# A change to a kernel

A Trainium2 kernel in Tile for eight cores. Each change is traced through the code before it is run; then its result is given, and at the end why.

## The inputs

From the reference program:

~~~python
D_MODEL = 1024
BATCH = 1
SEQ = 256
DEPTH = 4
N_MIXERS = 3
MOBA_HEADS = 8
MOBA_HEAD_DIM = D_MODEL // MOBA_HEADS
MOBA_BLOCK = 256
MOBA_TOPK = 3
MOBA_Q_BLOCK = 64
SCONV_WIDTH = 3
GDN_HEADS = 8
GDN_HEAD_DIM = D_MODEL // GDN_HEADS
GDN_CONV_WIDTH = 4
GDN_CHUNK = 64
FFN_DIM = 2816
FFN_CONV_WIDTH = 3
NORM_EPS = 1e-6
NEG_INF = -1e30
N_MOBA = (DEPTH + 2) // 3
N_SCONV = (DEPTH + 1) // 3
N_GDN = DEPTH // 3
kernel_name = 'hybrid_moba_shortconv_gdn_convffn'
_drawn_inputs = setup_float32
def setup_float32(seed: int = 0) -> dict:
    key = jax.random.key(0)
    ks = jax.random.split(key, 24)
    f32 = jnp.float32
    d = D_MODEL
    def dense(k, shape):
        return jax.random.normal(k, shape, f32) * (shape[-2] ** -0.5)
    def gain(k, shape):
        return 1.0 + 0.02 * jax.random.normal(k, shape, f32)
    def conv(k, shape):
        return jax.random.normal(k, shape, f32) * (shape[-2] ** -0.5)
    dt = jnp.exp(jax.random.uniform(ks[14], (N_GDN, GDN_HEADS), f32, math.log(1e-3), math.log(1e-1)))
    return {
        'x': jax.random.normal(ks[0], (BATCH, SEQ, d), f32),
        'mix_norm': gain(ks[1], (DEPTH, d)),
        'ffn_norm': gain(ks[2], (DEPTH, d)),
        'final_norm': gain(ks[3], (d,)),
        'moba_w_qkv': dense(ks[4], (N_MOBA, d, 3 * d)),
        'moba_w_o': dense(ks[5], (N_MOBA, d, d)),
        'sconv_w_in': dense(ks[6], (N_SCONV, d, 3 * d)),
        'sconv_conv': conv(ks[7], (N_SCONV, SCONV_WIDTH, d)),
        'sconv_w_out': dense(ks[8], (N_SCONV, d, d)),
        'gdn_w_in': dense(ks[9], (N_GDN, d, 4 * d + 2 * GDN_HEADS)),
        'gdn_conv': conv(ks[10], (N_GDN, GDN_CONV_WIDTH, 3 * d)),
        'gdn_a_log': jnp.log(jax.random.uniform(ks[11], (N_GDN, GDN_HEADS), f32, 1.0, 16.0)),
        'gdn_dt_bias': dt + jnp.log(-jnp.expm1(-dt)),
        'gdn_norm': gain(ks[12], (N_GDN, GDN_HEAD_DIM)),
        'gdn_w_o': dense(ks[13], (N_GDN, d, d)),
        'ffn_w_up': dense(ks[15], (DEPTH, d, 2 * FFN_DIM)),
        'ffn_conv': conv(ks[16], (DEPTH, FFN_CONV_WIDTH, 2 * FFN_DIM)),
        'ffn_w_down': dense(ks[17], (DEPTH, FFN_DIM, d)),
    }
def setup_float32(seed=0):
    import zlib
    import numpy as np
    out = dict(_drawn_inputs(seed))
    spreads = {}
    factors = {}
    for name, (base, spread) in spreads.items():
        noise = np.random.default_rng([zlib.crc32(name.encode()), seed]).standard_normal(out[name].shape)
        drawn = base * np.exp(spread * noise) if base else spread * noise
        out[name] = jnp.asarray(drawn.astype(out[name].dtype))
    for name, factor in factors.items():
        out[name] = (out[name] * factor).astype(out[name].dtype)
    return out
def setup_inputs():
    return {k: jnp.asarray(v).astype(jnp.bfloat16) for k, v in setup_float32(0).items()}
~~~

## The kernel

This version passes the check below. Parts that the changes do not touch are left out, as marked.

~~~python
import ml_dtypes
import numpy as np
import concourse.bass as bass
from concourse import mybir
BF = mybir.dt.bfloat16
F32 = mybir.dt.float32
ALU = mybir.AluOpType
AF = mybir.ActivationFunctionType
AX = mybir.AxisListType
D = 1024
SEQ = 256
NP = 2
PT = SEQ // NP
OT = PT // 8
FF = 2816
FS = FF // 8
OFF = (0, 128, 224)
EPS = 1e-6
NEG = -1e30
GROUPS = [list(range(8))]
LC = tuple(float(c) for c in np.polynomial.chebyshev.Chebyshev.interpolate(
    lambda t: np.log1p(t) / np.maximum(t, 1e-12), 4, domain=[0, 1]).convert(kind=np.polynomial.Polynomial).coef)
BIAS = 4.0
CORES = ("core_a", "core_b", "hbm")
def input_shard_spec():
    return {
        "moba_w_o": (None, CORES, None),
        "sconv_w_out": (None, CORES, None),
        "gdn_w_o": (None, CORES, None),
        "ffn_w_down": (None, CORES, None),
    }
def _tables():
    j = np.arange(128)[:, None]
    i = np.arange(128)[None, :]
    b16 = (i // 16 == j // 16) & (i != j)
    t = [np.where(i >= j, 0.0, NEG), np.where(j >= i, 0.0, NEG), b16 * -1.0, b16 * -1.0, (i == j) * 1.0, (i == j) * 1.0]
    for b in (16, 32, 64):
        t.append(((j // b == i // b + 1) & ((i // b) % 2 == 0)) * 1.0)
    return np.stack(t, axis=1).astype(ml_dtypes.bfloat16)
class LZ:
    def __init__(self, k, root, shape, fn, key=None):
        self.k, self.root, self.shape, self.fn, self.key = k, root, tuple(shape), fn, key
    def get(self):
        return self.fn()
    def __getitem__(self, i):
        return LZ(self.k, self.root, np.broadcast_to(np.int8(0), self.shape)[i].shape, lambda: self.fn()[i], self.key)
    def on(self, key):
        return LZ(self.k, self.root, self.shape, self.fn, key)
    def unsqueeze(self, i):
        sh = list(self.shape)
        sh.insert(i, 1)
        return LZ(self.k, self.root, sh, lambda: self.fn().unsqueeze(i), self.key)
    def to_broadcast(self, sh):
        return LZ(self.k, self.root, sh, lambda: self.fn().to_broadcast(sh), self.key)
    def rearrange(self, pat, **kw):
        lhs, rhs = pat.split("->")
        def parse(t):
            out, cur = [], None
            for w in t.replace("(", " ( ").replace(")", " ) ").split():
                if w == "(":
                    cur = []
                elif w == ")":
                    out.append(cur)
                    cur = None
                elif cur is None:
                    out.append([w])
                else:
                    cur.append(w)
            return out
        size = dict(kw)
        for grp, n in zip(parse(lhs), self.shape):
            free = [w for w in grp if w not in size]
            known = 1
            for w in grp:
                known *= size.get(w, 1)
            for w in free:
                size[w] = n // known
        sh = []
        for grp in parse(rhs):
            n = 1
            for w in grp:
                n *= size[w]
            sh.append(n)
        return LZ(self.k, self.root, sh, lambda: self.fn().rearrange(pat, **kw), self.key)
class Root:
    def __init__(self, kind, tag, nbufs, dt):
        self.kind, self.tag, self.nbufs, self.dt = kind, tag, nbufs, dt
        self.ops, self.last_w, self.readers = [], {}, {}
        self.last_any = None
        self.prev = None
class Op:
    def __init__(self, eng, dur, lat, fn, name):
        self.eng, self.dur, self.lat, self.fn, self.name = eng, dur, lat, fn, name
        self.preds, self.succs = {}, []
        self.new = []
        self.xfer = 0.0
        self.roots = []
class Eng:
    def __init__(self, k, name, real):
        self._k, self._n, self._r = k, name, real
    def __getattr__(self, f):
        def call(*a, **kw):
            return self._k.rec(self._n, self._r, f, a, kw)
        return call
class K:
    def __init__(self, tc, ins, outs):
        self.tc, self.nc, self.ins, self.out = tc, tc.nc, ins, outs[0]
        nc = self.nc
        self.n = 0
        self.ops, self.loads = [], []
        self.T, self.V, self.S, self.G = (Eng(self, n, e) for n, e in
                                          (("T", nc.tensor), ("V", nc.vector), ("S", nc.scalar), ("G", nc.gpsimd)))
        self.tagseq = {}
    def mk(self, kind, pool, shape, dt, name, tag, bufs):
        self.n += 1
        nm = f"{name}_{self.n}"
        root = Root(kind, tag, bufs, dt)
        cell = []
        def get():
            if not cell:
                cell.append(getattr(self, pool).tile(list(shape), dt, name=nm, tag=tag, bufs=bufs))
            return cell[0]
        q = self.tagseq.setdefault(tag, [])
        root.prev = q[-1] if q else None
        root.idx = len(q)
        q.append(root)
        return LZ(self, root, shape, get)
    def ps(self, p=None):
        p = self.p if p is None else p
        return self.mk("ps", "psum", [128, 512], F32, "ps", f"ps{p}", 4)
    def psb(self, p=None):
        p = self.p if p is None else p
        return self.mk("ps", "psum", [128, 1024], BF, "psb", f"ps{p}", 4)
    def w(self, shape, dt, tag, bufs=1):
        return self.mk("sb", "work", shape, dt, tag, f"{tag}_{self.p}", bufs)
    def c(self, shape, dt, name, tag=None):
        return self.mk("sb", "const", shape, dt, name, tag or name, 1)
    def link(self, op, reads, writes):
        for z in reads + writes:
            r = z.root
            if op not in r.ops:
                r.ops.append(op)
                op.roots.append(r)
        def dep(o, lat):
            if o is not op:
                op.preds[o] = max(op.preds.get(o, 0.0), lat)
        for z in reads:
            r = z.root
            if z.key is None:
                for o in r.last_w.values():
                    dep(o, o.lat)
            else:
                for kk in (z.key, None):
                    if kk in r.last_w:
                        dep(r.last_w[kk], r.last_w[kk].lat)
        for z in writes:
            r = z.root
            keys = list(set(r.last_w) | set(r.readers)) if z.key is None else [z.key, None]
            for kk in keys:
                if kk in r.last_w:
                    o = r.last_w[kk]
                    dep(o, 0.0 if o.eng == op.eng else o.lat)
                for o in r.readers.get(kk, ()):
                    dep(o, 0.0 if o.eng == op.eng else 0.1)
        for z in reads + writes:
            r = z.root
            if r.kind == "ps":
                o = r.last_any
                if o is not None and o.eng != op.eng:
                    dep(o, o.lat)
        for z in reads + writes:
            if z.root.kind == "ps":
                z.root.last_any = op
        for z in reads:
            z.root.readers.setdefault(z.key, []).append(op)
        for z in writes:
            r = z.root
            if z.key is None:
                r.last_w, r.readers = {None: op}, {}
            else:
                r.last_w[z.key] = op
                r.readers[z.key] = []
    def cost(self, eng, f, out, reads, kw):
        def size(z):
            n = 1
            for v in z.shape[1:]:
                n *= v
            return n
        n = size(out)
        if eng == "T":
            mv = kw.get("rhs", reads[0])
            n = size(mv)
            f32 = mv.root.dt == F32
            return max(0.027, n * 0.00049 + 0.003) * (4 if f32 else 1), 0.19
        ptr = sum(1 for a in ("scalar1", "scalar2", "scalar", "scale", "bias") if isinstance(kw.get(a), LZ))
        psum = any(z.root.kind == "ps" for z in reads)
        n = max([n] + [size(z) for z in reads if f == "tensor_reduce"])
        if eng == "V":
            per = 0.00104
            if f in ("tensor_scalar", "tensor_copy") and not psum and ptr == 0:
                per = 0.0005
            if f == "tensor_tensor_scan":
                per *= 1.9
            return 0.069 + n * per + (0.06 if ptr and n > 4 else 0), 0.14
        if eng == "S":
            return (0.051 if psum else 0.09) + n * 0.00083 + (0.09 if ptr else 0) + (0.093 if "accum_out" in kw else 0), 0.14
        if kw.get("op") is ALU.pow:
            return 0.66 if n > 1 else 0.505, 0.1
        if f == "tensor_tensor":
# ... lines 210 to 212 left out
        return 0.03 + n * 0.0015, 0.1
    def rec(self, eng, real, f, a, kw):
        res = lambda v: v.get() if isinstance(v, LZ) else v
        op = Op(eng, 0, 0, lambda: getattr(real, f)(*[res(v) for v in a], **{k: res(v) for k, v in kw.items()}), f)
        outs = [v for k, v in kw.items() if k in ("out", "accum_out") and isinstance(v, LZ)]
        ins_ = [v for k, v in kw.items() if k not in ("out", "accum_out") and isinstance(v, LZ)]
        if a:
            outs = [a[0]] + outs
            ins_ = [v for v in a[1:] if isinstance(v, LZ)] + ins_
        op.dur, op.lat = self.cost(eng, f, outs[0], ins_, kw)
        op.p = self.p
        self.link(op, ins_, outs)
        self.ops.append(op)
        return op
    def xchg(self, out, send, pattern, us):
        i = self.xi
        self.xi += 1
        def fn():
            cc = self.cc
            o, s = out.get(), send.get()
            inc = cc.remote_dma_broadcast_einops(o, s, remote_sem=cc.sems[i], **pattern)
            cc.wait_inc(cc.sems[i], inc, acquire=[o])
        op = Op("G", 0.09, 0.33, fn, "xchg")
        op.xfer = us
        op.p = self.p
        self.link(op, [send], [out])
        self.ops.append(op)
        return op
    def load(self, out, in_, us, eng="sync"):
        op = Op("SP", 0.05, 0.95, None, "load")
        op.xfer = us
        op.q = eng
        op.fn = lambda: getattr(self.nc, eng).dma_start(out=out.get(), in_=in_)
        self.link(op, [], [out])
        self.loads.append(op)
        return op
    def schedule(self):
        ops = self.ops
        allops = self.loads + ops
        for i, o in enumerate(allops):
            o.i = i
        for o in allops:
            for q in o.preds:
                q.succs.append(o)
        for o in ops:
            o.new = [r for r in o.roots if r.tag in self.tagseq and r.ops[0].name != "load"]
        order, st = [], {o: len(o.succs) for o in allops}
        stack = [o for o in allops if st[o] == 0]
        while stack:
            o = stack.pop()
            order.append(o)
            for q in o.preds:
                st[q] -= 1
                if st[q] == 0:
                    stack.append(q)
        for o in order:
            o.tail = o.dur + (o.xfer + 0.4 if o.name == "xchg" else 0) + max([s.tail + s.preds[o] for s in o.succs], default=0.0)
        for o in self.loads:
            o.start = o.fin = 0.0
        for it in range(4):
            self.simulate()
# ... lines 274 to 276 left out
    def simulate(self):
# ... lines 278 to 280 left out
        dma = 0.0
        for o in self.ops:
            npred[o] = sum(1 for q in o.preds if q.name != "load")
            if npred[o] == 0:
                cand[o.eng].append(o)
        left, done_t = len(self.ops), {}
        rleft = {}
        for o in self.ops + self.loads:
            for r in o.roots:
                if r not in rleft:
                    rleft[r] = len([q for q in r.ops if q.name != "load"])
        freed, alloc = {}, set()
        seq = 0
        tag_alloc = dict.fromkeys(self.tagseq, 0)
        def slot(o):
            t = 0.0
            for r in o.new:
                if r in alloc:
                    continue
                if tag_alloc[r.tag] < r.idx and o.name != "load":
                    if not all(x.ops[0].name == "load" for x in self.tagseq[r.tag][tag_alloc[r.tag]:r.idx]):
                        return None
                if r.idx >= r.nbufs:
                    seqs = self.tagseq[r.tag]
                    fr = sorted(freed[x] for x in seqs[:r.idx] if x in freed)
                    if len(fr) < r.idx - r.nbufs + 1:
                        return None
                    t = max(t, fr[r.idx - r.nbufs])
            return t
        while left:
            best = None
            for e, cs in cand.items():
                els = []
                for o in cs:
                    t = slot(o)
                    if t is None:
                        continue
                    for q, lat in o.preds.items():
                        t = max(t, q.fin + lat)
                    els.append((t, o))
                if not els:
                    continue
                te = max(free[e], min(t for t, _ in els))
                t, o = max(((t, o) for t, o in els if t <= te + 0.06), key=lambda x: x[1].tail + (BIAS if x[1].p == 0 else 0.0))
                ts = max(t, free[e])
                if best is None or ts < best[0]:
                    best = (ts, o)
            assert best is not None, "no instruction can run"
            ts, o = best
            cand[o.eng].remove(o)
            o.start, o.seq = ts, seq
            seq += 1
            free[o.eng] = ts + o.dur
            o.fin = ts + o.dur
            if o.name == "xchg":
                o.ds = max(ts + 0.45, dma)
                dma = o.fin = o.ds + o.xfer
            for r in o.new:
                if r not in alloc:
                    alloc.add(r)
                    tag_alloc[r.tag] = max(tag_alloc[r.tag], r.idx + 1)
            for r in o.roots:
                rleft[r] -= 1
                if rleft[r] == 0:
                    freed[r] = max(q.fin for q in r.ops) + 0.1
            for s in o.succs:
                if s.name == "load":
                    continue
                npred[s] -= 1
                if npred[s] == 0:
                    cand[s.eng].append(s)
            left -= 1
        self.freed = freed
        self.total = max(o.fin for o in self.ops)
    def place(self):
        busy = sorted((o.ds, o.ds + o.xfer) for o in self.ops if o.name == "xchg")
        t = 1.4
        j = 0
        for o in self.loads:
            rel = 0.0
            for r in o.roots:
                if r.idx >= r.nbufs:
                    old = self.tagseq[r.tag][r.idx - r.nbufs]
                    rel = max(rel, self.freed[old] + 0.3)
            for q, lat in o.preds.items():
                if q.name != "load":
                    rel = max(rel, q.fin + lat)
            t = max(t, rel + (1.3 if rel else 0))
            j = 0
            while j < len(busy):
                a, b = busy[j]
                if b <= t:
                    j += 1
                elif a >= t + o.xfer - 0.15:
                    break
                else:
                    t = b
                    j += 1
            o.start, o.fin = t, t + o.xfer
            t = o.fin
    def emit(self):
        evs = [(o.start, 1, o.seq, o) for o in self.ops]
        comp = sorted((o for o in self.ops if o.eng in "TVS"), key=lambda o: o.fin)
        prev = 0.0
        for i, o in enumerate(self.loads):
            want = o.start - 1.3
            a = None
            for c in comp:
                if c.fin > want:
                    break
                a = c
            if want < 3.0 or o.q != "sync":
                a = None
            o.anchor = a
            t = max(prev, want, max([q.fin for q in o.preds if q.name != "load"], default=0.0),
                    max([self.freed[r.prev] for r in o.roots if r.prev is not None and r.idx >= r.nbufs], default=0.0))
            if a is None and want < 3.0:
                t = -1.0
            first = min([s.start for s in o.succs], default=1e9)
            t = min(t, first - 1e-6)
            prev = t
            evs.append((t, 0, i, o))
        evs.sort(key=lambda e: e[:3])
        for t, _, _, o in evs:
            b = o.fn()
            if o.name == "load":
                if o.anchor is not None:
                    self.tc.add_manual_dep(b.ins, o.anchor.b.ins.name, mybir.DependencyInfo(
                        mybir.DependencyClass.Sync, mybir.DependencyReason.DATA), reason="pace weight loads")
            else:
                o.b = b
    def setup(self):
        nc, ins, G = self.nc, self.ins, self.G
        self.p = 0
        self.ident = self.c([128, 128], BF, "ident")
        G.memset(self.ident[:], 0.0)
        G.affine_select(out=self.ident[:], in_=self.ident[:], compare_op=ALU.not_equal, fill=1.0,
                        base=0, pattern=[[-1, 128]], channel_multiplier=1)
        self.mhalf = self.c([128, 2], F32, "mhalf")
        G.memset(self.mhalf[:], -0.5)
        self.identf = self.c([128, 128], F32, "identf")
        G.tensor_copy(out=self.identf[:], in_=self.ident[:])
        self.onesf = self.c([128, 128], F32, "onesf")
        G.memset(self.onesf[:], 1.0)
        self.onec = self.c([128, 2], BF, "onec")
        G.memset(self.onec.on(0)[:, 0:1], 1.0 / 1024.0)
        G.memset(self.onec.on(1)[:, 1:2], 1.0)
        pid = self.pid
        x = ins["x"]
        self.grow = self.c([44, 128], BF, "grow")
        self.growm = self.c([32, 128], BF, "growm")
        self.xrow = [self.c([128, D], BF, f"xrow{p}") for p in range(NP)]
        self.load(self.growm[:], ins["mix_norm"].rearrange("l (c n) -> (l c) n", n=128), 0.05, "scalar")
        self.load(self.xrow[0][:], x[0, 0:PT, :], 0.76)
        self.load(self.xrow[1][:], x[0, PT:2 * PT, :], 0.76, "scalar")
        self.wqkv, self.wo = [None, None], {}
        self.wup, self.wdn = [None] * 4, [None] * 4
        self.load_qkv(0)
        self.xown_r = self.c([32, D], BF, "xownr")
        for p in range(NP):
            self.load(self.xown_r.on(p)[p * OT:(p + 1) * OT, :],
                      x[0].rearrange("(p r t) d -> p (r t) d", p=NP, r=8)[p, bass.ds(pid * OT, OT), :], 0.1)
        self.load(self.grow.on(0)[0:32, :], ins["ffn_norm"].rearrange("l (c n) -> (l c) n", n=128), 0.05)
        self.load(self.grow.on(1)[32:40, :], ins["final_norm"].rearrange("(c n) -> c n", n=128), 0.01)
        self.load(self.grow.on(2)[40:43, :], ins["sconv_conv"][0][:, bass.ds(pid * 128, 128)], 0.01)
        self.load(self.grow.on(3)[43:44, :], ins["gdn_norm"][0:1, :], 0.01)
        slopes = nc.inline_tensor(np.array([[-(2.0 ** -(r + 1))] for r in range(8)], np.float32), name="slopes_tab")
        self.slope = self.c([128, 1], F32, "slope")
        self.load(self.slope[:], slopes[bass.ds(pid, 1), :].to_broadcast([128, 1]), 0.06)
        self.grow2 = self.c([84, 128], BF, "grow2")
        fc = ins["ffn_conv"].rearrange("l k (g n) -> (l k g) n", g=2)
        for j in range(3):
            self.load(self.grow2.on(j)[24 * j:24 * j + 24, :], fc[:, bass.ds(pid * FS + OFF[j], 128)], 0.04)
        gc = ins["gdn_conv"][0].rearrange("k (s n) -> (k s) n", s=3)
        self.load(self.grow2.on(3)[72:84, :], gc[:, bass.ds(pid * 128, 128)], 0.02)
        self.load_wo("moba0", "moba_w_o", 0)
        self.load_ffn(0)
        self.load_sc()
# ... lines 459 to 464 left out
    def load_qkv(self, j):
        self.wqkv[j] = self.c([128, 8, 3, 128], BF, "wqkv")
        src = self.ins["moba_w_qkv"][j].rearrange("(k p) (g n) -> p k g n", p=128, g=3)
        for g in (0, 2, 1):
            for h in range(2):
                self.load(self.wqkv[j].on((g, h))[:, 4 * h:4 * h + 4, g, :], src[:, 4 * h:4 * h + 4, g, bass.ds(self.pid * 128, 128)], 0.73)
    def load_wo(self, key, name, j):
        self.wo[key] = t = self.c([128, D], BF, f"wo_{name}")
        for h in range(2):
            self.load(t.on(h)[:, 512 * h:512 * h + 512], self.ins[name][j][:, 512 * h:512 * h + 512], 0.4)
# ... lines 475 to 487 left out
    def load_sc(self):
        self.wsc = self.c([128, 8, 3, 128], BF, "wsc")
        src = self.ins["sconv_w_in"][0].rearrange("(k p) (g n) -> p k g n", p=128, g=3)
        for g in (1, 2, 0):
            for h in range(2):
                self.load(self.wsc.on((g, h))[:, 4 * h:4 * h + 4, g, :], src[:, 4 * h:4 * h + 4, g, bass.ds(self.pid * 128, 128)], 0.73)
        self.load_wo("sconv", "sconv_w_out", 0)
# ... lines 495 to 513 left out
    def prep(self):
        T, V, G = self.T, self.V, self.G
        self.gT = self.c([128, 76], F32, "gT")
        pt = self.psb(0)
        T.transpose(pt[:, 0:32], self.growm[:], self.ident[0:32, 0:32])
        V.tensor_copy(out=self.gT.on(0)[:, 0:32], in_=pt[:, 0:32])
    def prep2(self):
        T, V, G = self.T, self.V, self.G
        pt = self.psb(0)
        T.transpose(pt[:, 0:44], self.grow[:], self.ident[0:44, 0:44])
        V.tensor_copy(out=self.gT.on(1)[:, 32:76], in_=pt[:, 0:44])
        self.xs = [self.c([128, 8, OT], F32, f"xs{p}") for p in range(NP)]
        pt = self.psb(1)
        for c in range(8):
            T.transpose(pt[:, c * 32:(c + 1) * 32], self.xown_r[:, c * 128:(c + 1) * 128], self.ident[0:32, 0:32])
        ptv = pt[:, 0:256].rearrange("p (c q t) -> p c q t", c=8, q=NP)
        for p in range(NP):
            V.tensor_copy(out=self.xs[p][:], in_=ptv[:, :, p, :])
        self.bias = self.c([128, NP, SEQ], BF, "abias")
        for p in range(NP):
            n = (p + 1) * PT
            self.p = p
            it = self.w([128, SEQ], F32, "pexp")
            G.iota(it[:, 0:n], pattern=[[-1, n]], base=p * PT, channel_multiplier=1, allow_small_or_imprecise_dtypes=True)
            b = self.bias.on(p)[:, p, 0:n]
            G.tensor_scalar(out=b, in0=it[:, 0:n], scalar1=self.slope[:, 0:1], scalar2=None, op0=ALU.mult)
            G.affine_select(out=b, in_=b, compare_op=ALU.is_ge, fill=NEG, base=p * PT, pattern=[[-1, n]], channel_multiplier=1)
    def prep3(self):
        T, V, G = self.T, self.V, self.G
        self.cT = self.c([128, 84], F32, "cT")
        pt = self.psb(0)
        T.transpose(pt[:, 0:84], self.grow2[0:84, :], self.ident[0:84, 0:84])
        V.tensor_copy(out=self.cT[:], in_=pt[:, 0:84])
        self.cTh = self.c([128, 84], F32, "cTh")
# ... lines 548 to 559 left out
        G.tensor_copy(out=self.sel16[:], in_=self.identf[0:OT, 0:OT].unsqueeze(1).to_broadcast([OT, 8, OT]))
    def diag(self, out, col, src):
        self.nd += 1
        if self.nd % 3:
            self.V.tensor_scalar(out=out, in0=self.ident[:], scalar1=src[:, col:col + 1], scalar2=None, op0=ALU.mult)
        else:
            self.S.activation(out=out, in_=self.ident[:], func=AF.Copy, scale=src[:, col:col + 1])
    def diag_ffn(self, l):
        self.dff[l] = self.c([128, 3, 6, 128], BF, f"dff{l % 2}")
        for g in range(2):
            for j in range(3):
                for k in range(3):
                    q = l * 6 + k * 2 + g
                    self.diag(self.dff[l].on((k, g, j))[:, k, g * 3 + j, :], 24 * j + q, self.cTh if g == 0 else self.cT)
    def diag_sc(self):
        self.dsc = self.c([128, 3, 128], BF, "dsc")
        for k in range(3):
            self.diag(self.dsc.on(k)[:, k, :], 72 + k, self.gT.on(1))
    def diag_gd(self):
        self.dgd = self.c([128, 4, 3, 128], BF, "dgd")
        for s in range(3):
            for k in range(4):
                self.diag(self.dgd.on((k, s))[:, k, s, :], 72 + k * 3 + s, self.cTh)
    def slot(self, p):
        i = self.nx[p] % 4
        self.nx[p] += 1
        b = self.xb[p]
        return LZ(self, self.ring(("x", p, i)), [128, 8, 128], lambda: b.get()[:, i])
    def rslot(self, p):
        i = self.nr[p] % 4
        self.nr[p] += 1
        b = self.rb[p]
        return LZ(self, self.ring(("r", p, i)), [128, 8, OT], lambda: b.get()[:, i])
    def ring(self, key):
        return self.rings.setdefault(key, Root("sb", key, 99, BF))
    def gather(self, send, r, us):
        self.xchg(r, send, dict(repeat="R p f -> S p R f"), us)
        return r
    def gbc(self, gi, n):
        g = self.gT.on(0 if gi < 4 else 1)
        return g[:, gi * 8:gi * 8 + 8].unsqueeze(2).to_broadcast([128, 8, n])
    def rsq(self, out, in_, n=1):
        np_ = out.shape[0]
        self.V.tensor_scalar(out=out, in0=in_, scalar1=EPS, scalar2=None, op0=ALU.add)
        self.G.tensor_tensor(out=out, in0=out, in1=self.mhalf[0:np_, 0:n], op=ALU.pow)
    def mm2(self, out, a, b):
        self.T.matmul(out, lhsT=a, rhs=b, start=True, stop=True)
    def first_norm(self, p):
        T, V, S = self.T, self.V, self.S
        xr = self.xrow[p]
        h = self.slot(p)
        for b in range(2):
            pt = self.psb()
            for c in range(4):
                T.transpose(pt[:, c * 128:(c + 1) * 128], xr[:, (4 * b + c) * 128:(4 * b + c + 1) * 128], self.ident[:])
            hv = h.on(b).rearrange("p r (c t) -> p c r t", c=8)
            if b == 0:
# ... lines 617 to 633 left out
    def reduce(self, p, rs, gi, last=False):
        T, V, S = self.T, self.V, self.S
        pr = self.ps()
        for r in range(8):
            T.matmul(pr[:, 0:128], lhsT=self.ident[:], rhs=rs[:, r, :], start=(r == 0), stop=(r == 7))
        xs = self.xs[p]
        x2 = xs[:].rearrange("p c t -> p (c t)")
# ... lines 641 to 664 left out
    def scale(self, out, in_, rb, n):
        self.V.tensor_tensor(out=out, in0=in_.rearrange("p (n t) -> p n t", n=n),
                             in1=rb.rearrange("p r t -> p (r t)").unsqueeze(1).to_broadcast([128, n, PT]), op=ALU.mult)
    def hc(self, h, c):
        return h[:, :, c * OT:(c + 1) * OT]
    def proj_w(self, h, wfun, ntile, out):
        for i in range(ntile):
            for k in range(8):
                self.T.matmul(out(i).rearrange("p (a b) -> p a b", a=8), lhsT=wfun(k, i), rhs=self.hc(h, k),
                              start=(k == 0), stop=(k == 7))
    def out_proj(self, p, lhs, rhs_list):
        send = self.w([128, 8, 128], BF, "ysend")
        for b in range(4):
            py = self.ps()
            for c2 in range(2):
                c = b * 2 + c2
                for j, rhs in enumerate(rhs_list):
                    self.T.matmul(py[:, c2 * 128:(c2 + 1) * 128], lhsT=lhs(j, c), rhs=rhs,
                                  start=(j == 0), stop=(j == len(rhs_list) - 1))
# ... lines 684 to 692 left out
    def ffn(self, l, p, hr):
        h, rb = hr
        V, S, T = self.V, self.S, self.T
        wup, wdn, ub = self.wup[l], self.wdn[l], self.ub[l % 2]
        t0 = 2 + p * PT
        prev = "z" if p == 0 else p - 1
        pc = []
        for g in range(2):
            pg = self.ps()
            self.proj_w(h, lambda k, i: wup.on((g, k // 2))[:, k, g, OFF[i]:OFF[i] + 128], 3, lambda i: pg[:, i * 128:(i + 1) * 128])
            self.scale(ub.on((p, g))[:, 3 * g:3 * g + 3, t0:t0 + PT], pg[:, 0:384], rb, 3)
        for g in range(2):
            o = self.ps()
            pc.append(o)
            for j in range(3):
                for k in range(3):
                    src = ub.on((p, g))[:, g * 3 + j, t0 - 2 + k:t0 - 2 + k + PT]
                    T.matmul(o[:, j * 128:(j + 1) * 128], lhsT=self.dff[l].on((k, g, j))[:, k, g * 3 + j, :],
                             rhs=src, start=(k == 0), stop=(k == 2))
# ... lines 712 to 721 left out
    def extra(self, out, read):
        for o in out.root.ops:
            if o.eng == "T":
                for q in read.root.last_w.get(read.key), :
                    if q is not None and q is not o:
                        o.preds[q] = max(o.preds.get(q, 0.0), q.lat)
                read.root.readers.setdefault(read.key, []).append(o)
    def moba(self, j, p, hr):
        h, rb = hr
        V, S, T = self.V, self.S, self.T
        w = self.wqkv[j]
        order = (0, 2, 1)
        pq = self.ps()
        self.proj_w(h, lambda k, i: w.on((order[i], k // 4))[:, k, order[i], :], 3, lambda i: pq[:, i * 128:(i + 1) * 128])
        kT, v = self.kT[j], self.v[j]
        qv = self.w([128, 2, 128], BF, "q")
# ... lines 738 to 742 left out
        s = self.ps()
        T.matmul(s[:, 0:n], lhsT=self.ident[:], rhs=self.bias.on(p)[:, p, 0:n], start=True, stop=False)
        T.matmul(s[:, 0:n], lhsT=q, rhs=kT[:, 0:n], start=False, stop=True)
        nm = self.w([128, 1], F32, "nm")
        V.tensor_reduce(out=nm[:], in_=s[:, 0:n], axis=AX.X, op=ALU.max, negate=True)
        pe = self.w([128, SEQ], F32, "pexp")
        ls = self.w([128, 1], F32, "ls")
        S.activation(out=pe[:, 0:n], in_=s[:, 0:n], func=AF.Exp, bias=nm[:, 0:1], accum_out=ls[:])
        rl = self.w([128, 1], F32, "rl")
        V.reciprocal(out=rl[:], in_=ls[:])
        pn = self.w([128, SEQ], BF, "pn")
        V.tensor_scalar(out=pn[:, 0:n], in0=pe[:, 0:n], scalar1=rl[:, 0:1], scalar2=None, op0=ALU.mult)
        pv = self.psb()
        T.transpose(pv[:, 0:128], vT, self.ident[:])
        S.activation(out=v.on(p)[:, p, :], in_=pv[:, 0:128], func=AF.Copy)
        pt = self.psb()
        for b in range(p + 1):
            T.transpose(pt[:, b * 128:(b + 1) * 128], pn[:, b * 128:(b + 1) * 128], self.ident[:])
        pT = self.w([128, SEQ], BF, "pT")
        V.tensor_copy(out=pT[:, 0:n], in_=pt[:, 0:n])
# ... lines 763 to 767 left out
        wo = self.wo[f"moba{j}"]
        return self.out_proj(p, lambda _, c: wo.on(c // 4)[:, c * 128:(c + 1) * 128], [o[:]])
    def sconv(self, p, hr):
        h, rb = hr
        V, T = self.V, self.T
        pp = self.ps()
        order = (1, 2, 0)
        self.proj_w(h, lambda k, i: self.wsc.on((order[i], k // 4))[:, k, order[i], :], 3, lambda i: pp[:, i * 128:(i + 1) * 128])
        cxb = self.w([128, 3, 128], BF, "act")
        self.scale(cxb[:], pp[:, 0:384], rb, 3)
        t0 = 2 + p * PT
        V.tensor_tensor(out=self.cx.on(p)[:, t0:t0 + PT], in0=cxb[:, 0, :], in1=cxb[:, 1, :], op=ALU.mult)
        pc = self.ps()
        for k in range(3):
            T.matmul(pc[:, 0:128], lhsT=self.dsc.on(k)[:, k, :], rhs=self.cx.on(p)[:, t0 - 2 + k:t0 - 2 + k + PT], start=(k == 0), stop=(k == 2))
        if p > 0:
            self.extra(pc, self.cx.on(p - 1))
        y = self.w([128, 128], BF, "o")
        V.tensor_tensor(out=y[:], in0=cxb[:, 2, :], in1=pc[:, 0:128], op=ALU.mult)
        wo = self.wo["sconv"]
        return self.out_proj(p, lambda _, c: wo.on(c // 4)[:, c * 128:(c + 1) * 128], [y[:]])
    def gdn_prep(self):
        G = self.G
        self.wbx = self.c([128, 8, 2, 128], BF, "wbx")
        selm = self.c([128, 16, 8], F32, "selm")
        G.tensor_tensor(out=selm[:], in0=self.wba[:].rearrange("p k (g r) -> p (k g) r", g=2),
                        in1=self.oht[:].unsqueeze(1).to_broadcast([128, 16, 8]), op=ALU.mult)
# ... lines 795 to 801 left out
        G.tensor_scalar(out=self.nega[:], in0=self.nega[:], scalar1=-1.0, scalar2=None, op0=ALU.mult)
        self.dtb = self.c([128, 1], F32, "dtb")
        G.tensor_copy(out=self.dtb[:], in_=self.gab.on(1)[:, 1:2])
    def gdn(self, p, hr):
        h, rb = hr
        V, S, T, G = self.V, self.S, self.T, self.G
        tab = self.tab
        pp = self.ps()
        self.proj_w(h, lambda k, i: self.wgd.on((i, k // 4))[:, k, i, :], 4, lambda i: pp[:, i * 128:(i + 1) * 128])
        pgt = self.ps()
        for g in range(2):
            for k in range(8):
                T.matmul(pgt[:, g * 128:(g + 1) * 128].rearrange("p (a b) -> p a b", a=8), lhsT=self.wbx[:, k, g, :],
                         rhs=self.hc(h, k), start=(k == 0), stop=(k == 7))
        t0 = 3 + p * PT
        gb = self.gbuf
        self.scale(gb.on(p)[:, :, t0:t0 + PT], pp[:, 0:384], rb, 3)
        pc = self.ps()
        for i in range(3):
            for k in range(4):
                T.matmul(pc[:, i * 128:(i + 1) * 128], lhsT=self.dgd.on((k, i))[:, k, i, :], rhs=gb.on(p)[:, i, t0 - 3 + k:t0 - 3 + k + PT],
                         start=(k == 0), stop=(k == 3))
        if p > 0:
# ... lines 825 to 835 left out
        zz = self.w([128, 128], F32, "zz")
        V.tensor_scalar(out=zz[:], in0=gl[:, 1, :], scalar1=self.dtb[:, 0:1], scalar2=0.0, op0=ALU.add, op1=ALU.max)
        y = self.w([128, 128], F32, "ylog")
        V.tensor_scalar(out=y[:], in0=u[:], scalar1=LC[4], scalar2=LC[3], op0=ALU.mult, op1=ALU.add)
# ... lines 840 to 849 left out
        V.tensor_tensor_scan(out=gc[:], data0=self.onesf[:], data1=zz[:], initial=0.0, op0=ALU.mult, op1=ALU.add)
        cols = self.w([128, 4], F32, "cols")
        cgc, cbe, ceg, cbg = (cols.on(i)[:, i:i + 1] for i in range(4))
        jk = self.w([128, 2, 128], F32, "jk")
        V.scalar_tensor_tensor(out=jk.on(0)[:, 0, :], in0=gc[:], scalar=1.0, in1=self.identf[:], op0=ALU.mult, op1=ALU.mult, accum_out=cgc)
# ... lines 855 to 861 left out
        G.tensor_tensor(out=db.on(0)[:, 0, :], in0=dec.on(0)[:, 0, :], in1=beta[:], op=ALU.mult)
# ... lines 863 to 873 left out
        self.rsq(rn[:], pn[:, 0:2], 2)
        ptr = self.psb()
        for i in range(3):
            T.transpose(ptr[:, i * 128:(i + 1) * 128], qs[:, i * 128:(i + 1) * 128], self.ident[:])
        qkt = self.w([128, 2, 128], BF, "qkt")
        V.tensor_scalar(out=qkt.on(0)[:, 0, :], in0=ptr[:, 0:128], scalar1=rn[:, 0:1], scalar2=128.0 ** -0.5, op0=ALU.mult, op1=ALU.mult)
        V.tensor_scalar(out=qkt.on(1)[:, 1, :], in0=ptr[:, 128:256], scalar1=rn[:, 1:2], scalar2=None, op0=ALU.mult)
        vbt = self.w([128, 128], BF, "vbt")
        V.tensor_scalar(out=vbt[:], in0=ptr[:, 256:384], scalar1=cbe, scalar2=None, op0=ALU.mult)
        pqk = self.psb()
        T.transpose(pqk[:, 0:128], qkt.on(0)[:, 0, :], self.ident[:])
        T.transpose(pqk[:, 128:256], qkt.on(1)[:, 1, :], self.ident[:])
        qk = self.w([128, 256], BF, "qk")
        V.tensor_copy(out=qk[:], in_=pqk[:, 0:256])
# ... lines 888 to 891 left out
        NN = self.w([128, 2, 128], F32, "NN")
# ... lines 893 to 895 left out
        Q = self.w([128, 2, 128], F32, "Q", 2)
        V.tensor_tensor(out=Q[:], in0=NN[:], in1=tab[:, 2:4, :], op=ALU.mult)
        P = self.w([128, 2, 128], F32, "P", 2)
        G.tensor_tensor(out=P[:], in0=Q[:], in1=tab[:, 4:6, :], op=ALU.add)
        ot = self.w([128, 3, 128], F32, "OT")
        G.tensor_tensor(out=ot[:], in0=NN[:, 1:2, :].to_broadcast([128, 3, 128]), in1=tab[:, 6:9, :], op=ALU.mult)
        for s in range(3):
# ... lines 903 to 905 left out
            Q = self.w([128, 2, 128], F32, "Q", 2)
# ... lines 907 to 912 left out
            P = P2
        for s in range(3):
            px = self.ps()
            self.mm2(px[:, 0:128], ot[:, s, :], P[:, 0, :])
            X = self.w([128, 128], F32, "X")
# ... lines 918 to 920 left out
            if s < 2:
# ... lines 922 to 924 left out
                P = P2
            else:
                TT = self.w([128, 128], BF, "TT")
# ... lines 928 to 931 left out
        G.tensor_scalar(out=gz[:], in0=gz[:], scalar1=self.gT.on(1)[:, 75:76], scalar2=0.5, op0=ALU.mult, op1=ALU.mult)
# ... lines 933 to 946 left out
        else:
# ... lines 948 to 959 left out
            pu = self.ps()
            T.matmul(pu[:, 0:128], lhsT=TT[:], rhs=vbt[:], start=True, stop=False)
            T.matmul(pu[:, 0:128], lhsT=wT[:], rhs=self.S1[:], start=False, stop=True)
            V.tensor_copy(out=vn[:], in_=pu[:, 0:128])
            po = self.ps()
            T.matmul(po[:, 0:128], lhsT=qd[:], rhs=self.S1[:], start=True, stop=False)
            T.matmul(po[:, 0:128], lhsT=at[:], rhs=vn[:], start=False, stop=True)
        ssj = self.w([128, 128], F32, "X")
        so = self.w([128, 1], F32, "so")
# ... lines 969 to 971 left out
        V.tensor_scalar(out=og[:], in0=po[:, 0:128], scalar1=so[:, 0:1], scalar2=None, op0=ALU.mult)
        pt = self.psb()
        T.transpose(pt[:, 0:128], og[:], self.ident[:])
        oT = self.w([128, 128], BF, "o")
        V.tensor_tensor(out=oT[:], in0=pt[:, 0:128], in1=gz[:], op=ALU.mult)
        wo = self.wo["gdn"]
        return self.out_proj(p, lambda _, c: wo.on(c // 4)[:, c * 128:(c + 1) * 128], [oT[:]])
    def finish(self, p, xg, rcol):
        pt = self.ps()
        self.mm2(pt[:, 0:128], xg[:].rearrange("p c t -> p (c t)"), self.identf[:])
        s = self.w([128, 128], BF, "hsend")
        self.V.tensor_scalar(out=s[:], in0=pt[:, 0:128], scalar1=rcol[:, 0:1], scalar2=None, op0=ALU.mult)
        return self.gather(s[:], self.slot(p), 0.73)
    def store(self, p, r):
        nc = self.nc
        dst = self.out[0].rearrange("(p r t) (c d) -> p c t r d", p=NP, r=8, c=8)[p]
        for c in range(8):
            (nc.sync if c % 2 else nc.scalar).dma_start(out=dst[c], in_=r.get()[c * OT:(c + 1) * OT])
    def build(self):
        self.setup()
        self.prep()
        self.nd = 0
        self.dff = [None] * 4
        hr = []
        for p in range(NP):
            self.p = p
            hr.append(self.first_norm(p))
        self.prep2()
        self.prep3()
        mix = [lambda p, h: self.moba(0, p, h), self.sconv, self.gdn, lambda p, h: self.moba(1, p, h)]
        def each(f):
            out = []
            for p in range(NP):
                self.p = p
                out.append(f(p))
            return out
        for l in range(4):
            if l == 1:
                self.diag_sc()
            if l == 2:
                self.diag_gd()
                self.gdn_prep()
            rs = each(lambda p: mix[l](p, hr[p]))
            hr = each(lambda p: self.reduce(p, rs[p], 4 + l))
            self.diag_ffn(l)
            rs = each(lambda p: self.ffn(l, p, hr[p]))
            hr = each(lambda p: self.reduce(p, rs[p], l + 1 if l < 3 else 8, last=(l == 3)))
        return each(lambda p: self.finish(p, *hr[p]))
    def run(self):
        tc, nc = self.tc, self.nc
        with tc.sbuf_pool(name="const", bufs=1) as self.const, \
                tc.sbuf_pool(name="work", bufs=1) as self.work, \
                tc.psum_pool(name="psum", bufs=4) as self.psum:
            NX = 8 * 3 * NP
            self.xb = [self.c([128, 4, 8, 128], BF, f"xb{p}") for p in range(NP)]
            self.rb = [self.c([128, 4, 8, OT], F32, f"rb{p}") for p in range(NP)]
            self.rings = {}
            self.nx, self.nr, self.xi = [0, 0], [0, 0], 0
            self.pid = nc.sync.partition_id()
            fin = self.build()
            self.schedule()
            with tc.manual_schedule():
                with tc.collective(replica_groups=GROUPS, shared_outs=[b.get()[:] for b in self.xb + self.rb], sems=NX) as self.cc:
                    self.emit()
                    for p in range(NP):
                        self.store(p, fin[p])
def kernel(tc, ins, outs):
    K(tc, ins, outs).run()
~~~

## The check

Each version is built for the chip and then run in the instruction-level simulator with its race detector on. The run must end, and the outputs must be finite and agree with the reference within bounds. A version can fail by a data race, a semaphore race, a deadlock, NaN or inf, wrong values, a read of memory that it has not written, or a refusal by the build. The simulator fills memory that was never written with NaN and refuses most reads of bytes that still belong to an earlier tile. Tile gives a tile its slot at its first write; tiles of one tag take their slots in the order in which the code first writes them, while other ready work may be reordered; a deadlock over slots is found when the kernel is built. The race detector takes semaphore waits and drains, with what follows from them, as order. Queue order serves between TensorE's matmuls and transposes, except in the row-tile case below; on another engine it does not order a compute instruction's write after an earlier compute instruction's read, whatever the distance. It also counts as data races, when nothing orders them, two engines on one PSUM bank and 32-partition quadrant, reads included; two matmuls from different row tiles of one tiling mode into one bank and quadrant; and two Pool instructions in which different Q7 cores both read or both write the same 16 partitions, the cores being counted from each operand's start partition. A wait on an engine's compute instruction covers its earlier compute instructions. Most reads of SBUF or PSUM bytes last written under another tensor's name are refused, padding included.

## Change 1, to the kernel above

~~~diff
--- before.py
+++ after.py
@@ -21,6 +21,7 @@
 LC = tuple(float(c) for c in np.polynomial.chebyshev.Chebyshev.interpolate(
     lambda t: np.log1p(t) / np.maximum(t, 1e-12), 4, domain=[0, 1]).convert(kind=np.polynomial.Polynomial).coef)
 BIAS = 4.0
+PSB = (4, 3)
 CORES = ("core_a", "core_b", "hbm")
 def input_shard_spec():
     return {
@@ -93,6 +94,7 @@
         self.eng, self.dur, self.lat, self.fn, self.name = eng, dur, lat, fn, name
         self.preds, self.succs = {}, []
         self.new = []
+        self.boost = 0.0
         self.xfer = 0.0
         self.roots = []
 class Eng:
@@ -127,10 +129,10 @@
         return LZ(self, root, shape, get)
     def ps(self, p=None):
         p = self.p if p is None else p
-        return self.mk("ps", "psum", [128, 512], F32, "ps", f"ps{p}", 4)
+        return self.mk("ps", "psum", [128, 512], F32, "ps", f"ps{p}", PSB[p])
     def psb(self, p=None):
         p = self.p if p is None else p
-        return self.mk("ps", "psum", [128, 1024], BF, "psb", f"ps{p}", 4)
+        return self.mk("ps", "psum", [128, 1024], BF, "psb", f"ps{p}", PSB[p])
     def w(self, shape, dt, tag, bufs=1):
         return self.mk("sb", "work", shape, dt, tag, f"{tag}_{self.p}", bufs)
     def c(self, shape, dt, name, tag=None):
@@ -321,7 +323,7 @@
                 if not els:
                     continue
                 te = max(free[e], min(t for t, _ in els))
-                t, o = max(((t, o) for t, o in els if t <= te + 0.06), key=lambda x: x[1].tail + (BIAS if x[1].p == 0 else 0.0))
+                t, o = max(((t, o) for t, o in els if t <= te + 0.06), key=lambda x: x[1].tail + x[1].boost + (BIAS if x[1].p == 0 else 0.0))
                 ts = max(t, free[e])
                 if best is None or ts < best[0]:
                     best = (ts, o)
@@ -378,6 +380,34 @@
                     j += 1
             o.start, o.fin = t, t + o.xfer
             t = o.fin
+    def warm(self):
+        W, COLS, N = 0.853, 900, 256
+        pe = sorted((o for o in self.ops if o.eng == "T"), key=lambda o: o.start)
+        out = []
+        def fn():
+            return self.nc.tensor.matmul(self.scr.get()[:, 0:N], lhsT=self.ident.get()[:], rhs=self.warmrhs.get()[:], start=True, stop=True)
+        end = pe[-1].start
+        t0 = self.warm_after.fin + 0.3
+        gaps, t = [], t0
+        cols = {}
+        for o in pe:
+            if o.start > t + 0.05:
+                gaps.append([t, o.start])
+            t = max(t, o.start + o.dur)
+            cols[int(o.start / W)] = cols.get(int(o.start / W), 0) + o.dur / 0.00051
+        for w in range(int(t0 / W), int(end / W)):
+            need = COLS - cols.get(w, 0)
+            here = [[max(a, w * W), min(b, (w + 1) * W)] for a, b in gaps if a < (w + 1) * W and b > w * W]
+            while need > 0 and here:
+                g = max(here, key=lambda g: g[1] - g[0])
+                if g[1] - g[0] < 0.12:
+                    break
+                op = Op("T", 0.13, 0, fn, "warm")
+                op.start = g[0]
+                out.append((g[0] + 1e-4, op))
+                g[0] += 0.135
+                need -= N
+        return out
     def emit(self):
         evs = [(o.start, 1, o.seq, o) for o in self.ops]
         comp = sorted((o for o in self.ops if o.eng in "TVS"), key=lambda o: o.fin)
@@ -400,11 +430,12 @@
             t = min(t, first - 1e-6)
             prev = t
             evs.append((t, 0, i, o))
+        evs += [(t, 2, i, o) for i, (t, o) in enumerate(self.warm())]
         evs.sort(key=lambda e: e[:3])
         for t, _, _, o in evs:
             b = o.fn()
             if o.name == "load":
-                if o.anchor is not None:
+                if o.anchor is not None and hasattr(o.anchor, "b"):
                     self.tc.add_manual_dep(b.ins, o.anchor.b.ins.name, mybir.DependencyInfo(
                         mybir.DependencyClass.Sync, mybir.DependencyReason.DATA), reason="pace weight loads")
             else:
@@ -416,6 +447,12 @@
         G.memset(self.ident[:], 0.0)
         G.affine_select(out=self.ident[:], in_=self.ident[:], compare_op=ALU.not_equal, fill=1.0,
                         base=0, pattern=[[-1, 128]], channel_multiplier=1)
+        for o in self.ops:
+            o.boost = 1e3
+        self.scr = self.mk("ps", "psum", [128, 512], F32, "scr", "scr", 1)
+        self.warmrhs = self.c([128, 256], BF, "warmrhs")
+        G.memset(self.warmrhs[:], 1.0).boost = 2e3
+        self.warm_after = self.ops[-1]
         self.mhalf = self.c([128, 2], F32, "mhalf")
         G.memset(self.mhalf[:], -0.5)
         self.identf = self.c([128, 128], F32, "identf")
@@ -1021,7 +1058,7 @@
         tc, nc = self.tc, self.nc
         with tc.sbuf_pool(name="const", bufs=1) as self.const, \
                 tc.sbuf_pool(name="work", bufs=1) as self.work, \
-                tc.psum_pool(name="psum", bufs=4) as self.psum:
+                tc.psum_pool(name="psum", bufs=1) as self.psum:
             NX = 8 * 3 * NP
             self.xb = [self.c([128, 4, 8, 128], BF, f"xb{p}") for p in range(NP)]
             self.rb = [self.c([128, 4, 8, OT], F32, f"rb{p}") for p in range(NP)]
~~~

### Trace

1. The diff in order.
- `PSB = (4, 3)` is a new constant. `ps` and `psb` pass it as `bufs`, so tag `ps0` keeps 4 slots and `ps1` drops to 3.
- `Op.boost` is a new number, added to the selection key in `simulate`.
- `warm()` makes extra matmuls into `self.scr`, reading `ident` and `warmrhs`.
- `emit` merges them as events of kind 2 and skips a pacing dependency whose anchor has no `b`.
- `setup` boosts the two `ident` ops and makes `scr` (PSUM, tag `scr`, 1 slot) and `warmrhs` ([128, 256] BF, 512 bytes per partition). It also memsets `warmrhs` and records `warm_after`.
- The PSUM pool default goes from 4 to 1.

2. PSUM space. Every `mk` on pool `psum` passes `bufs` explicitly: `ps{p}` through `PSB[p]`, and `scr` with 1. The pool default is therefore not consulted. Each tile is one bank: 512 F32 is 2048 bytes, and 1024 BF is 2048 bytes. The total is 4 + 3 + 1 = 8 banks, exactly the eight that the Trainium skill gives per partition. `warmrhs` adds 512 bytes of SBUF, and the full SBUF total cannot be formed from the printed lines.

3. Does `simulate` know about three slots? `root.nbufs` is set from the same `bufs` argument. For `ps1` with idx 3, `slot` requires `len(fr) >= 1`; with idx 10 it requires 8 freed, and takes `fr[7]` as the earliest time. The planned order therefore respects three live tiles, and `tag_alloc[r.tag] < r.idx` keeps first writes in order.

A tile counts as freed once `rleft` reaches 0, at `max(q.fin) + 0.1`. All its accessors have then started before the new tile's first writer, and `emit` sorts by start. In emitted order each reused slot has its old users ahead of its new user, so no wait points forward.

4. Could the plan itself get stuck at `assert best is not None`? That needs three unfreed `ps1` tiles that can only finish through a later one.
- In `ffn`, each `pg` is emptied by `scale`; then the two `o` tiles are live together, which is 2 tiles.
- In `out_proj`, `py` goes one at a time over four trips.
- In `moba`, `pq` feeds q, k and v; `s` feeds `nm` and `pe`; `pv` and `pt` are copied out.
- In `gdn`, `pp` is emptied by `scale` and a gate read, `pgt` by the gate math and `pc` by the convolution activation. Later, `pu` goes to `vn`, and `po` needs `vn`: the dependency runs from earlier to later.
- `rb` is the second tensor of `scale` beside a PSUM `in0`, so it lies in SBUF if the passing version computes properly, and holds no bank.

Parts of `gdn`, `reduce` and `moba` are left out; the printed lines show no tile that waits on one allocated three places later.

5. `boost` and the order of the first Pool operations. `G.memset(self.warmrhs[:], 1.0)` returns the `Op` through `rec`, so `.boost = 2e3` is legal. At time 0 the memsets of `ident` and `warmrhs` are both candidates, and 2e3 beats 1e3. So `warmrhs` goes first, lasting about 0.03 + 256·0.0015 = 0.414. The `ident` memset starts at 0.414, and the `affine_select` no sooner than about 0.74.

`warm_after` is the `warmrhs` memset, so `t0` is about 0.714, before `ident` holds the identity. Is that a read of unwritten bytes?

6. First trip of `warm`. Window 0 runs from 0 to 0.853. The first real PE operation transposes `growm` after a load, so the gap begins at 0.714 and the piece here is [0.714, 0.853], 0.139 long, above 0.12. One matmul is emitted at 0.7141.

By then both memsets have been emitted: `warmrhs` at 0 and `ident` at 0.414. Whatever a memset costs, the `ident` one starts when `warmrhs` ends, at `fin`, while the matmul comes at `fin + 0.3`. The matmul thus reads zeros from `ident`, which is finite and written. Its result lands in `scr`, which nothing reads. Tile orders it after the `ident` memset and makes the `affine_select` wait for it, so the write-after-read is covered.

7. A middle window. With 300 columns already busy, `need` is 600 and falls to 344, 88 and −168: three matmuls, spaced 0.135 within a gap. `g[0]` grows or `need` falls on each trip, so the loop ends. The last window is `int(end / W) - 1`, bounded by the last PE start.

8. Legality of the matmul. `lhsT` is [128, 128] BF in SBUF, `rhs` [128, 256] BF in SBUF, and the output [128, 256] F32 is 1024 bytes of one bank. `start=True` overwrites and clears the accumulation bits of that bank only. Does it wipe a partial sum in a neighbouring group? `scr` has its own bank, and the Trainium skill limits the clear to the bank written. Successive warm writes are all TensorE with full 128-row operands, so no second row tile appears, and no other engine touches that bank.

9. Event mechanics. The sort key is `e[:3]`; kinds 0, 1 and 2 with their own indices never compare `Op` objects. Warm operations are absent from `self.ops`, so `freed`, `rleft` and `comp` never see them. `scr` has no recorded operations, and its `tagseq` entry only adds a zero to `tag_alloc`. `scr.get()` makes one tile, cached in `cell`.

10. The skipped pacing dependency. An anchor lacks `b` only if the load is emitted before it, which the clamp `t = min(t, first - 1e-6)` can cause. The dependency carries the reason "pace weight loads"; data order comes from Tile's own tracking. Could a load precede the last readers of its slot's former tile? `t` includes `self.freed[r.prev]`, and only that clamp lowers it. Whether it bites depends on the timed plan and on lines of `schedule` left out, so it stays a residual risk, not a finding.

11. Weighing. Nothing certain was found. The riskiest new access is the first warm matmul's read of `ident` before `affine_select`. It is closed by `G.memset(self.ident[:], 0.0)` being emitted earlier and by the unread `scr`. Next come a stuck `ps1` tag, which would stop the plan at `assert best is not None`, and an early load, which would show as a deadlock. The forecast is that the version passes.

Verdict before the run: it passes the check (chance of passing: 83 in 100).

### Result

The version passed the check.

## Why change 1 passed

A near version read memory that it had not written, or went out of bounds:

~~~text
concourse.bass_interp.WorkerFailure: Worker process crashed during simulation: 2 (exit code 1), 3 (exit code 1), 4 (exit code 1), 5 (exit code 1), 6 (exit code 1), 7 (exit code 1), 8 (exit code 1)
Worker 2 raised RuntimeError: Attempt to read data for sbuf tensor warmrhs_7_145 (id: 22) accessed memory that's uninitialized
(The other workers' errors are in this exception's `raised`, and on stderr.)
~~~

From that version to this one:

~~~diff
--- before.py
+++ after.py
@@ -95,4 +95,5 @@
         self.preds, self.succs = {}, []
         self.new = []
+        self.boost = 0.0
         self.xfer = 0.0
         self.roots = []
@@ -323,5 +324,5 @@
                     continue
                 te = max(free[e], min(t for t, _ in els))
-                t, o = max(((t, o) for t, o in els if t <= te + 0.06), key=lambda x: x[1].tail + (BIAS if x[1].p == 0 else 0.0))
+                t, o = max(((t, o) for t, o in els if t <= te + 0.06), key=lambda x: x[1].tail + x[1].boost + (BIAS if x[1].p == 0 else 0.0))
                 ts = max(t, free[e])
                 if best is None or ts < best[0]:
@@ -387,5 +388,6 @@
             return self.nc.tensor.matmul(self.scr.get()[:, 0:N], lhsT=self.ident.get()[:], rhs=self.warmrhs.get()[:], start=True, stop=True)
         end = pe[-1].start
-        gaps, t = [], 2.6
+        t0 = self.warm_after.fin + 0.3
+        gaps, t = [], t0
         cols = {}
         for o in pe:
@@ -394,5 +396,5 @@
             t = max(t, o.start + o.dur)
             cols[int(o.start / W)] = cols.get(int(o.start / W), 0) + o.dur / 0.00051
-        for w in range(int(2.6 / W), int(end / W)):
+        for w in range(int(t0 / W), int(end / W)):
             need = COLS - cols.get(w, 0)
             here = [[max(a, w * W), min(b, (w + 1) * W)] for a, b in gaps if a < (w + 1) * W and b > w * W]
@@ -446,7 +448,10 @@
         G.affine_select(out=self.ident[:], in_=self.ident[:], compare_op=ALU.not_equal, fill=1.0,
                         base=0, pattern=[[-1, 128]], channel_multiplier=1)
+        for o in self.ops:
+            o.boost = 1e3
         self.scr = self.mk("ps", "psum", [128, 512], F32, "scr", "scr", 1)
         self.warmrhs = self.c([128, 256], BF, "warmrhs")
-        G.memset(self.warmrhs[:], 1.0)
+        G.memset(self.warmrhs[:], 1.0).boost = 2e3
+        self.warm_after = self.ops[-1]
         self.mhalf = self.c([128, 2], F32, "mhalf")
         G.memset(self.mhalf[:], -0.5)
~~~

The danger is a warm matmul emitted ahead of its operands' writers. `warm()` is not recorded through `link`, so the plan sees no edge from `G.memset(self.warmrhs[:], 1.0)` to any matmul. With no successors, that memset's `tail` is only its own `dur`.

In the near version it had no `boost`. It has no predecessors and is ready at time 0, so to be emitted after a warm matmul, as the message shows, it must have fallen behind other Pool work. Warm matmuls could start from the fixed time 2.6, and the run refused: "sbuf tensor warmrhs_7_145 ... accessed memory that's uninitialized". The near version's planned times are not printed.

Here `.boost = 2e3` puts the memset first on Pool, and `t0 = self.warm_after.fin + 0.3` starts the gaps after its planned end, however long it takes. The `o.boost = 1e3` loop puts the `ident` memset next. It starts when the first ends, so it too is emitted before `t0`.

Tile then sees both writes before the read and adds the waits. The deciding rule comes from the code, `evs.sort(key=lambda e: e[:3])`, and from the message. PSUM also fits: 4 + 3 + 1 banks, the eight the Trainium skill gives per partition.

On a chip. No chip run of this version is shown, and a pass in the simulator leaves that open.

The trace in hindsight. The forecast was right. Steps 5 and 6 decided it: memset first, `t0` 0.3 after its end, `ident` memset emitted in between. One clause is false: step 10 says that only the clamp lowers `t`, but `t = -1.0` also does, for a load with `a is None and want < 3.0`.

Recounted: 0.414 and 0.714; the gap piece of 0.139; 600, 344, 88, −168; 8 freed at idx 10; eight banks.

Step 4 rested partly on left-out lines of `gdn`, `reduce` and `moba`, and inferred where `rb` lies. Step 5's memset cost passes unseen lines of `cost`, though step 6 argues without it. Step 10 stayed open.

The pass settles the doubts of steps 4 and 10 for this build only: three `ps1` slots do not deadlock and no load is emitted harmfully early. Step 2's unformed SBUF total also fits.

To carry over. When instructions are added outside a scheduler's dependency record, check that each operand's first write is emitted before them by construction, not by a fixed time; a compute instruction with no recorded successors has only its own duration as its `tail`, so it can be planned late.
